# A change to a kernel

A Trainium2 kernel in Tile. Each change is traced through the code before it is run; then its result is given, and at the end why.

## The inputs

From the reference program:

~~~python
D_MODEL = 2048
BATCH = 1
SEQ = 512
DEPTH = 1
DEC_BATCH = 8
DEC_SEQ = 16
PAST_LEN = 512
CHUNK = 64
Q_BLOCK = 128
FOX_HEADS = 8
FOX_HEAD_DIM = 128
FOX_WIDTH = FOX_HEADS * FOX_HEAD_DIM
GDN_HEADS = 8
GDN_DK = 128
GDN_DV = 128
GDN_KEY_WIDTH = GDN_HEADS * GDN_DK
GDN_VAL_WIDTH = GDN_HEADS * GDN_DV
GDN_CONV_CH = 2 * GDN_KEY_WIDTH + GDN_VAL_WIDTH
CONV_W = 4
PLE_DIM = 256
LN_EPS = 1e-5
RMS_EPS = 1e-6
FOX_SCALE = FOX_HEAD_DIM ** -0.5
GDN_SCALE = GDN_DK ** -0.5
DEEPNORM_ALPHA = (2 * DEPTH) ** 0.25
DEEPNORM_BETA = (8 * DEPTH) ** -0.25
SEGMENTS = (FOX_WIDTH, FOX_WIDTH, FOX_WIDTH, FOX_HEADS, FOX_WIDTH,
            GDN_CONV_CH, GDN_HEADS, GDN_HEADS, GDN_VAL_WIDTH,
            D_MODEL, D_MODEL)
SPLIT_IDX = tuple(int(i) for i in np.cumsum(SEGMENTS)[:-1])
N_IN = int(sum(SEGMENTS))
kernel_name = 'fox_gdn_parallel_streaming_encoder'
~~~

The reference program's inputs, by name, type and shape:

~~~text
x_prompt: float32 [1, 512, 2048]
x_sample: float32 [8, 16, 2048]
cache_fox_k: float32 [1, 8, 512, 8, 128]
cache_fox_v: float32 [1, 8, 512, 8, 128]
cache_fox_logf: float32 [1, 8, 512, 8]
state_gdn_conv: float32 [1, 8, 3, 3072]
state_gdn: float32 [1, 8, 8, 128, 128]
p_prompt: float32 [1, 1, 512, 256]
p_sample: float32 [1, 8, 16, 256]
w_in: float32 [1, 2048, 12312]
fox_f_bias: float32 [1, 8]
gdn_conv_w: float32 [1, 4, 3072]
gdn_a_log: float32 [1, 8]
gdn_dt_bias: float32 [1, 8]
gdn_norm_w: float32 [1, 128]
w_out_fox: float32 [1, 1024, 2048]
w_out_gdn: float32 [1, 1024, 2048]
w_out: float32 [1, 2048, 2048]
ln_g: float32 [1, 2048]
ln_b: float32 [1, 2048]
w_pl_proj: float32 [1, 256, 2048]
w_pl_gate: float32 [1, 2048, 2048]
pl_norm_w: float32 [1, 2048]
~~~

## The kernel

This version passes the check below. Parts that the changes do not touch are left out, as marked.

~~~python
from collections import deque
from contextlib import ExitStack
import numpy as np
import concourse.bass as bass
import concourse.tile as tile
from concourse import mybir
F32 = mybir.dt.float32
F32R = mybir.dt.float32r
BF16 = mybir.dt.bfloat16
I32 = mybir.dt.int32
AF = mybir.ActivationFunctionType
ALU = mybir.AluOpType
AX = mybir.AxisListType
P = 128
DM = 2048
T = 640
NPT = 512
HALF = 320
# ... lines 19 to 27 left out
RMS_EPS = 1e-6
# ... lines 29 to 34 left out
def bcast(row_ap, n, reps):
    return bass.AP(row_ap.tensor, row_ap.offset, [[0, reps], [1, n]])
def body(x):
    return x[:, x.shape[-1] - HALF:]
class Kernel:
# ... lines 40 to 50 left out
    def __init__(self, tc, ins, outs):
        self.clock, self.busy, self.wrote, self.paced = 0.0, [0.0, 0.0, 0.0], {}, False
        self.tc, self.nc, self.i, self.o = tc, tc.nc, ins, outs
        self.lanes, self.every = [], 2
# ... lines 55 to 80 left out
    def watch(self, gen):
        b = list(self.busy)
        n = next(gen) or 1
# ... lines 84 to 87 left out
    def lane(self, dry=False):
        q = {"gens": deque(), "wake": 0, "t": 0.0, "dry": dry}
        self.lanes.append(q)
        return q
    def tick(self):
        self.now += 1
        for q in self.lanes:
            if q["gens"] and q["wake"] <= self.now and q["t"] <= self.clock and (
                    q["dry"] or not self.paced or (self.now % self.every == 0 and self.banks_free())):
                self.step(q)
    def step(self, q):
        while q["gens"]:
            try:
                n, q["t"] = self.watch(q["gens"][0])
                q["wake"] = self.now + n
                return
            except StopIteration:
                q["gens"].popleft()
    def until(self, cond):
        while not cond():
            self.clock += 0.88
            self.tick()
    def par(self, *gens):
        live = [[g, 0, 0.0] for g in gens]
        while live:
# ... lines 113 to 131 left out
    def zt(self, shape, tag, bufs=1, name=None):
        return self.zp.tile(shape, F32, tag=tag, name=name or tag, bufs=bufs)
# ... lines 134 to 145 left out
    def plan(self):
# ... lines 147 to 150 left out
        while c < n:
            if c in self.short:
                for x in ("S2", "b"):
                    self.wsums[c, x] = self.tc.dram_tile([P, 1024], F32, name=f"ws{c}{x}")
# ... lines 155 to 160 left out
            if c in self.later:
                for x in ("S1", "S2", "b", "S3"):
                    self.wsums[c, x] = self.tc.dram_tile([P, 1024], F32, name=f"ws{c}{x}")
# ... lines 164 to 168 left out
            if self.PAIR0 <= c < self.PAIR0 + self.PAIRS * 2:
                self.halves += [(c, 0, "wr", 4), (c + 1, 0, "wr", 4), (c + 1, 1, "sr", 3), (c, 1, "wr", 3)]
                o = [("p", (c, 0), 0),
                     ("s", (c, "S1"), (c + 1, 0), (c + 1, 1), ALU.add),
                     ("s", (c, "S2"), (c, "S1"), (c, 0), ALU.subtract),
                     ("p", (c, "S2"), 1),
                     ("s", (c + 1, 0), (c, 0), (c + 1, 0), ALU.subtract),
                     ("p", (c, 1), 2),
                     ("s", (c, "S2"), (c, 1), (c, "S2"), ALU.subtract),
# ... lines 178 to 185 left out
            cs = range(c, c + (2 if c == 0 else 1))
            for p in range(4):
                for x in cs:
# ... lines 189 to 191 left out
            c += len(cs)
# ... lines 193 to 209 left out
    def weight_sums(self, tiles, pairs, waits):
        nc = self.nc
        q = tiles[0].shape[-1]
        if len(waits) > 3:
            yield waits[3]
        for c in self.later[pairs]:
            w, short = self.i["w"], c in self.short
            size = 512 if short else 1024
            for p in range(0, size, q):
                sl = slice(p, min(p + q, size))
                up = slice(sl.start + 512, sl.stop + 512)
                b, d, a, e = (t[:, 0:sl.stop - p] for t in tiles)
                src = [w[2 * c + 1][:, sl], w[2 * c + 1][:, up], w[2 * c][:, sl], w[2 * c][:, up]] if short else \
                    [w[2 * c + 2 + i % 2 - i // 2 * 2][:, sl] for i in range(4)]
                for t, x in zip((b, d, a, e), src):
                    nc.sync.dma_start(out=t, in_=x)
                yield waits[0]
                for n, (o, x, y, op) in enumerate(((d, b, d, ALU.add), (b, a, b, ALU.subtract), (a, d, a, ALU.subtract),
                                                   (e, e, a, ALU.subtract))):
                    nc.gpsimd.tensor_tensor(out=o, in0=x, in1=y, op=op)
                    if n == 1:
                        yield 1
                yield waits[1]
                for x, t in (("S1", d), ("b", b), ("S2", a), ("S3", e)):
                    o = {"S1": "S2", "S3": "b"}.get(x, x) if short else x
                    nc.sync.dma_start(out=self.wsums[c, o][:, sl if o == x else up], in_=t)
                yield waits[2]
# ... lines 237 to 249 left out
    def w_piece(self):
# ... lines 251 to 258 left out
        nc.vector.tensor_tensor(out=lo, in0=src, in1=hi.bitcast(F32), op=ALU.subtract)
# ... lines 260 to 272 left out
    def wk(self, c, k):
        hi, lo = self.wq[c, k // 4]
        s = slice((k % 4) * P, (k % 4) * P + P)
        return hi[:, s], lo[:, s]
    def split(self, src):
# ... lines 278 to 281 left out
        nc.vector.tensor_tensor(out=lo, in0=src, in1=hi.bitcast(F32), op=ALU.subtract)
        return hi, lo
    def split_scaled(self, src, g, pair):
# ... lines 285 to 288 left out
        nc.gpsimd.tensor_tensor(out=lo[:, 0:2], in0=pair, in1=hi[:, 0:2].bitcast(F32), op=ALU.subtract)
        nc.scalar.mul(hi[:, 2:], src, g)
        nc.vector.scalar_tensor_tensor(out=lo[:, 2:], in0=src, scalar=g, in1=hi[:, 2:].bitcast(F32), op0=ALU.mult,
                                       op1=ALU.subtract)
# ... lines 293 to 325 left out
    def wide(self, banks, fin, after=None):
# ... lines 327 to 329 left out
        for s in range(16):
# ... lines 331 to 333 left out
            for t, ps in enumerate(banks):
                if t:
                    self.w_ahead()
                sl = slice(t * P, (t + 1) * P)
# ... lines 338 to 346 left out
    def pair(self, xf, fin, each=None, uv=None, half=False):
# ... lines 348 to 350 left out
        u, v = uv or (self.zt([P, HALF], "u"), self.zt([P, HALF], "v"))
        banks = {}
        def run(i, form, bank, more=False):
# ... lines 354 to 357 left out
            for k in range(last + 1):
# ... lines 359 to 361 left out
                if half and ((c, i), 0) not in self.wq:
                    self.until(lambda: (self.w_ahead(), ((c, i), 0) in self.wq)[1])
                wh, wl = self.wq[(c, i), k // 4]
                w = slice((k % 4) * P, (k % 4) * P + P)
# ... lines 366 to 417 left out
    def rows(self, small):
# ... lines 419 to 424 left out
        for hf in range(2):
            nc.vector.tensor_copy(out=sm[:, hf * HALF:(hf + 1) * HALF], in_=small[hf][:, 0:HALF])
# ... lines 427 to 486 left out
        nc.vector.tensor_tensor(out=self.gtl, in0=gp[:, 0:40].rearrange("p (a b) -> p a b", b=8),
                                in1=self.colT[:, :, 8:16], op=ALU.subtract)
# ... lines 489 to 494 left out
    def sfx(self):
# ... lines 496 to 499 left out
        nc.vector.tensor_tensor_scan(out=lf, data0=self.ones[0:64, 0:1].to_broadcast([64, NPT]), data1=lf,
# ... lines 501 to 512 left out
    def load_bias(self, h):
# ... lines 514 to 516 left out
        self.nc.sync.dma_start(out=nbd, in_=bass.AP(self.sfd.tensor, self.sfd[h * 8].offset,
# ... lines 518 to 529 left out
    def fox(self, h, q, k):
# ... lines 531 to 543 left out
        def parts(x, n, tag):
# ... lines 545 to 547 left out
            nc.vector.tensor_tensor(out=lo, in0=x, in1=hi.bitcast(F32), op=ALU.subtract)
# ... lines 549 to 554 left out
        yield from self.par(self.fox_dec(h, q, k), self.fox_pro(h, q, k, qp, kp, sg))
    def fox_dec(self, h, q, k):
# ... lines 557 to 568 left out
        xd = self.zt([P, T], "xd")
        cq = self.colT[:, 4, h:h + 1]
        nc.vector.scalar_tensor_tensor(out=xd[:, 0:NPT], in0=nbd, scalar=cq, in1=s1, op0=ALU.subtract, op1=ALU.add)
        nc.vector.scalar_tensor_tensor(out=xd[:, NPT:T], in0=nb[:, NPT:T], scalar=cq, in1=s2[:, 0:P],
                                       op0=ALU.subtract, op1=ALU.add)
        nc.vector.tensor_tensor(out=xd[:, NPT:T], in0=xd[:, NPT:T], in1=self.cb[:, C_MD:C_MD + P], op=ALU.add)
# ... lines 575 to 579 left out
        yield from self.softmax(xd, T)
        yield 2
        pt = self.dps()
        for c in range(4):
            nc.tensor.transpose(pt[:, c * P:(c + 1) * P], xd[:, c * P:(c + 1) * P], self.ident)
# ... lines 585 to 589 left out
        nc.tensor.transpose(pt[:, 0:P], xd[:, NPT:T], self.ident)
# ... lines 591 to 593 left out
        while self.qkdone[0] < h:
# ... lines 595 to 607 left out
        self.on = self.zt([P, P], "sq", 1, "on")
# ... lines 609 to 614 left out
    def fox_out(self, h, sg, og):
# ... lines 616 to 618 left out
        nc.vector.tensor_tensor(out=og[:, NPT:T], in0=pt[:, 0:P], in1=sg[:, NPT:T], op=ALU.mult)
        nc.sync.dma_start(out=self.ogd[h], in_=og)
        self.outdone = h
        yield 2
    def fox_pro(self, h, q, k, qp, kp, sg):
# ... lines 624 to 627 left out
        def scores(i):
# ... lines 629 to 632 left out
            else:
                self.mm3(s[:, 0:w], [x[:, (i - 1) * P:i * P] for x in qp], kp, slice(0, w), True, True)
            xs = self.zt([P, NPT], "xs", 2)
            nc.vector.scalar_tensor_tensor(out=xs[:, 0:w], in0=nb[:, 0:w], scalar=self.colT[:, i, h:h + 1],
                                           in1=s[:, 0:w], op0=ALU.subtract, op1=ALU.add)
            nc.vector.tensor_tensor(out=xs[:, i * P:w], in0=xs[:, i * P:w], in1=self.cb[:, C_MP:C_MP + P], op=ALU.add)
            return xs
        xs, pT, og = [scores(0)], None, None
        def output(i):
# ... lines 642 to 646 left out
            sl = slice(i * P, (i + 1) * P)
            nc.vector.tensor_tensor(out=og[:, sl], in0=ops[:, 0:P], in1=sg[:, sl], op=ALU.mult)
# ... lines 649 to 656 left out
        def rest():
# ... lines 658 to 662 left out
            self.ends["gens"].append(self.fox_out(h, sg, og))
        for i in range(4):
            if i:
                if i == 2:
                    while self.outdone < h - 1:
                        yield 2
                    og = self.zt([P, T], "og")
# ... lines 670 to 675 left out
                self.qkdone[0] = h
            yield from self.softmax(xs[i], P * (i + 1))
            yield 2
        self.chunks["gens"].append(rest())
    def scale_e(self, re):
        nc = self.nc
        tags, e = [("kt", 3), ("vr", 3), ("lt", 2), ("qk", 3)], {}
        def load(n):
            e[n] = self.zt([P, T], *tags[n % 4], "es")
            nc.sync.dma_start(out=e[n], in_=self.ed[n])
# ... lines 686 to 693 stand in the diff
            nc.vector.scalar_tensor_tensor(out=e[n], in0=e[n], scalar=self.plw[:, n:n + 1], in1=re, op0=ALU.mult,
                                           op1=ALU.mult)
            yield 2
            nc.sync.dma_start(out=self.es[n], in_=e[n])
        yield 2
        self.scaled = True
    def strip_evac(self, ps, ct):
        nc = self.nc
        st = self.zt([P, SW], "strip")
        nc.gpsimd.memset(st[:, 0:3], 0.0)
# ... lines 704 to 709 left out
    def conv_silu(self, strip, ct, h, c, dst):
# ... lines 711 to 727 left out
        while self.done[c] < h - (2, 1, 3)[c]:
# ... lines 729 to 737 left out
    def gdn(self, h, kq, v):
        nc, cb = self.nc, self.cb
        while not self.scaled or self.chdone < h - 3 or min(self.ready) < h:
# ... lines 741 to 744 left out
        kt = self.zt([P, 5, P], "kt", 3)
        vr = self.zt([P, 5, P], "vr", 3)
        pk, pd = self.sps(), self.sps()
        for t in range(4):
            nc.tensor.transpose(pk[:, t * P:(t + 1) * P], kq[:, 0, t * P:(t + 1) * P], self.ident)
        nc.tensor.transpose(pd[:, 0:P], kq[:, 0, NPT:T], self.ident)
        nc.tensor.transpose(pd[:, P:2 * P], v[:, NPT:T], self.ident)
        nc.tensor.transpose(pd[:, 2 * P:3 * P], kq[:, 1, NPT:T], self.ident)
        nc.scalar.copy(out=kt[:, 0:4, :], in_=pk.rearrange("p (a b) -> p a b", b=P))
        nc.scalar.copy(out=kt[:, 4, :], in_=pd[:, 0:P])
        nc.scalar.copy(out=vr[:, 4, :], in_=pd[:, P:2 * P])
# ... lines 756 to 759 left out
        for x, p in ((v, pv), (kq[:, 1, :], pq)):
# ... lines 761 to 763 left out
        nc.scalar.copy(out=vr[:, 0:4, :], in_=pv.rearrange("p (a b) -> p a b", b=P))
# ... lines 765 to 769 left out
        for t in range(5):
            nc.scalar.activation(junk, kt[:, t, :], AF.Square, accum_out=ss[:, t:t + 1])
        dt = self.zt([P, 5, P], "dt")
        for t in range(5):
            m = C_DP if t < 4 else C_DD
            nc.vector.scalar_tensor_tensor(out=dt[:, t, :], in0=gr[:, t * P:(t + 1) * P],
                                           scalar=self.colT[:, t, 8 + h:9 + h], in1=cb[:, m:m + P],
                                           op0=ALU.subtract, op1=ALU.add)
# ... lines 778 to 781 left out
        nc.vector.tensor_single_scalar(ss, ss, RMS_EPS, op=ALU.add)
        r = self.rsqrt(ss, 10, "rr")
        cs = self.zt([P, 5, 5], "cs", 4)
        rk = r[:, 0:5]
        nc.vector.tensor_tensor(out=cs[:, 3, :], in0=rk, in1=self.gtl[:, :, h], op=ALU.mult)
        nc.vector.tensor_tensor(out=cs[:, 0, :], in0=ss[:, 0:5], in1=rk, op=ALU.mult)
        nc.vector.tensor_tensor(out=cs[:, 2, :], in0=rk, in1=self.ecol[:, :, 8 + h], op=ALU.mult)
        nc.vector.tensor_tensor(out=cs[:, 1, :], in0=cs[:, 2, :], in1=rk, op=ALU.mult)
        nc.vector.tensor_single_scalar(cs[:, 4, :], r[:, 5:10], GDN_SCALE, op=ALU.mult)
        yield 2
        for t in range(5):
            nc.scalar.mul(kt[:, t, :], kt[:, t, :], cs[:, 3, t:t + 1])
        for t in range(5):
            nc.scalar.mul(vr[:, t, :], vr[:, t, :], cs[:, 0, t:t + 1])
        yield 2
        while self.merged < h - 2:
            yield
        lt = self.zt([P, 5, P], "lt", 2)
        qk = self.zt([P, 5, P], "qk", 3)
        for t0 in (0, 2, 4):
            pp = self.sps()
            for t in range(t0, min(t0 + 2, 5)):
                o = (t - t0) * 256
                x = slice(t * P, (t + 1) * P)
                nc.tensor.matmul(pp[:, o:o + 256].rearrange("p (a b) -> p a b", a=2), kq[:, 0, x], kq[:, :, x],
                                 start=True, stop=True)
            yield 2
            for t in range(t0, min(t0 + 2, 5)):
                o = (t - t0) * 256
                nc.vector.scalar_tensor_tensor(out=lt[:, t, :], in0=pp[:, o:o + P], scalar=cs[:, 1, t:t + 1],
                                               in1=dt[:, t, :], op0=ALU.mult, op1=ALU.mult)
                nc.vector.scalar_tensor_tensor(out=qk[:, t, :], in0=pp[:, o + P:o + 256], scalar=rk[:, t:t + 1],
                                               in1=dt[:, t, :], op0=ALU.mult, op1=ALU.mult)
            yield (2 if t0 < 4 else 1)
        nc.vector.tensor_tensor(out=gr, in0=gr, in1=kq[:, 1, :], op=ALU.mult)
        self.done[0] = h
        self.blocks["gens"].append(self.gdn_blocks(h, kq, lt, qk, gr, kt, vr, cs))
    def gdn_blocks(self, h, kq, lt, qk, qg, kt, vr, cs):
        nc = self.nc
        for a in range(4):
# ... lines 822 to 850 stand in the diff
        st = self.zt([P, 8, P], "st")
        nc.sync.dma_start(out=st, in_=self.i["st"][h])
        for src, pad in ((kq[:, 0, NPT:T], self.kpad), (qg[:, NPT:T], self.gpad)):
            for par in range(2):
                nc.gpsimd.tensor_copy(
                    out=pad.rearrange("p (j two) c -> p j two c", two=2)[:, :, par, 16 * par:16 * par + 16],
                    in_=src.rearrange("p (j two c) -> p j two c", two=2, c=16)[:, :, par, :])
        dd = [slice(32 * a, 32 * a + 32) for a in range(4)]
        for a in range(4):
            nc.gpsimd.tensor_copy(out=uu[dd[a], :, dd[a]], in_=u0[dd[a], :, :])
        yield from self.par(self.gdn_pro(h, kq, lt, qk, qg, kt, vr, cs, u0),
                            self.gdn_dec(h, qk, kt, vr, cs, st))
        self.chdone = h
        self.ends["gens"].append(self.gdn_out(h, self.ob, cs))
    def gdn_out(self, h, ob, cs):
        nc = self.nc
        sg = self.zt([P, T], "og")
# ... lines 868 to 870 left out
        for t in range(5):
            nc.scalar.activation(junk, ob[:, t, :], AF.Square, accum_out=ms[:, t:t + 1])
        yield 2
        rqs = cs[:, 4, :]
        nc.vector.tensor_tensor(out=ms, in0=ms, in1=rqs, op=ALU.mult)
        nc.vector.tensor_tensor(out=ms, in0=ms, in1=rqs, op=ALU.mult)
        nc.vector.tensor_scalar(out=ms, in0=ms, scalar1=1.0 / P, scalar2=RMS_EPS, op0=ALU.mult, op1=ALU.add)
# ... lines 878 to 880 left out
        for t in range(5):
            nc.scalar.mul(ob[:, t, :], ob[:, t, :], f[:, t:t + 1])
        yield (10 if h < 7 else 3)
        og = sg
        po = self.sps()
        for t in range(4):
            nc.tensor.transpose(po[:, t * P:(t + 1) * P], ob[:, t, :], self.ident)
        nc.vector.scalar_tensor_tensor(out=og[:, 0:NPT], in0=po, scalar=self.nw, in1=sg[:, 0:NPT],
                                       op0=ALU.mult, op1=ALU.mult)
        po = self.sps()
        nc.tensor.transpose(po[:, 0:P], ob[:, 4, :], self.ident)
        nc.vector.scalar_tensor_tensor(out=og[:, NPT:T], in0=po[:, 0:P], scalar=self.nw, in1=sg[:, NPT:T],
                                       op0=ALU.mult, op1=ALU.mult)
        yield 2
        if h < 7:
            nc.sync.dma_start(out=self.ogd[8 + h], in_=og)
        else:
            self.last = og
        self.gdone = h
# ... lines 900 to 906 stand in the diff
            for j in range(4):
                nc.tensor.matmul(pd[32 * j:32 * j + 32, 0:P], self.kpad[:, 2 * j + par, :], st[:, 2 * j + par, :],
                                 start=(par == 0), stop=(par == 1))
        rp = self.zt([P, P], "sq", 4, "rp")
        nc.vector.scalar_tensor_tensor(out=rp, in0=pd[:, 0:P], scalar=self.negc[:, 4, h:h + 1], in1=vr[:, 4, :],
                                       op0=ALU.mult, op1=ALU.add)
        yield 4
        pd = self.sps()
        nc.tensor.matmul(pd[:, 0:P], self.uu[:, 4, :], rp, start=True, stop=True)
        vn = self.zt([P, P], "vnd")
        nc.scalar.mul(vn, pd[:, 0:P], cs[:, 2, 4:5])
        vm = self.zt([P, 2, P], "vm")
        nc.gpsimd.tensor_tensor(out=vm, in0=vn[:, None, :].to_broadcast([P, 2, P]),
                                in1=cb[:, C_EO:C_EO + 2, None].to_broadcast([P, 2, P]), op=ALU.mult)
# ... lines 921 to 926 left out
        nc.tensor.matmul(pd[:, 0:P], qk[:, 4, :], vn, start=False, stop=True, skip_group_check=True)
        nc.scalar.copy(out=ob[:, 4, :], in_=pd[:, 0:P])
        yield 2
        for j0 in (0, 2):
            pd = [self.sps(), self.sps()]
            for j, p in zip((j0, j0 + 1), pd):
                g = slice(32 * j, 32 * j + 32)
                nc.tensor.matmul(p[:, 0:2 * P].rearrange("p (a b) -> p a b", b=P), kt[g, 4, :], vm[g],
# ... lines 935 to 942 left out
    def gdn_pro(self, h, kq, lt, qk, qg, kt, vr, cs, u0):
        nc, uu = self.nc, self.uu
        m0 = self.zt([P, 4, 32], "m0")
        nc.vector.transpose(out=m0, in_=u0[:, 0:4, :])
# ... lines 947 to 951 left out
        for t in range(4):
            for a in (0, 64):
                nc.tensor.matmul(px[a + 32:a + 64, 32 * t:32 * t + 32], lt[a:a + 32, t, a + 32:a + 64],
# ... lines 955 to 960 left out
        for t in range(4):
            nc.tensor.matmul(px[32:64, 32 * t:32 * t + 32], u0[32:64, t, :], xx[32:64, t, :], start=True, stop=True)
# ... lines 963 to 965 left out
        for t in range(4):
            for a in (0, 64):
                nc.tensor.matmul(pu[a:a + 32, 32 * t:32 * t + 32], xx[a + 32:a + 64, t, :], u0[a + 32:a + 64, t, :],
# ... lines 969 to 974 left out
        for t in range(4):
            nc.tensor.matmul(px[64:128, t * 64:(t + 1) * 64], lt[0:64, t, 64:128], t1[:, t, :], start=True, stop=True)
        self.merged = h
# ... lines 978 to 987 left out
        for t in range(4):
            tl = slice(t * P, (t + 1) * P)
            if s is None:
                rp = vr[:, t, :]
            else:
                pd = self.sps()
                nc.tensor.matmul(pd[:, 0:P], kq[:, 0, tl], s, start=True, stop=True)
# ... lines 995 to 997 left out
                nc.vector.scalar_tensor_tensor(out=rp, in0=pd[:, 0:P], scalar=self.negc[:, t, h:h + 1],
                                               in1=vr[:, t, :], op0=ALU.mult, op1=ALU.add)
# ... lines 1000 to 1003 left out
            nc.scalar.mul(vn, pd[:, 0:P], cs[:, 2, t:t + 1])
            yield 2
            pd = self.sps()
            nc.tensor.matmul(pd[:, 0:P], kt[:, t, :], vn, start=True, stop=True)
# ... lines 1008 to 1014 left out
            if s is not None:
                nc.tensor.matmul(po[:, 0:P], qg[:, tl], s, start=True, stop=False)
            nc.tensor.matmul(po[:, 0:P], qk[:, t, :], vn, start=(s is None), stop=True)
            nc.scalar.copy(out=self.ob[:, t, :], in_=po[:, 0:P])
# ... lines 1019 to 1024 left out
    def run(self, ctx):
        nc, tc = self.nc, self.tc
        nc.push_inst_callback(self.saw)
        ctx.callback(nc.pop_inst_callback)
        self.cst = ctx.enter_context(tc.tile_pool(name="cst", bufs=1))
        self.xp = ctx.enter_context(tc.tile_pool(name="xp", bufs=KT))
        self.wp = ctx.enter_context(tc.tile_pool(name="wp", bufs=2))
        self.ps = ctx.enter_context(tc.tile_pool(name="ps", bufs=4, space=bass.MemoryType.PSUM))
        dr = tc.dram_tile
        self.ogd = [dr([P, T], F32, name=f"ogd{i}") for i in range(16)]
# ... lines 1035 to 1041 stand in the diff
        self.sgf = [dr([P, T], F32, name=f"sgf{i}") for i in range(2 * H)]
        self.sgd = self.sgf[H:]
        self.qkd = {(h, i): dr([P, T], F32, name=f"qkd{h}{i}") for h in (0, *self.APART) for i in range(2)}
        self.vd = dr([5, P, 1024], F32, name="vd")
        self.kc, self.vc, self.bias = {}, {}, {}
        self.plan()
        self.col = 0
        self.op = [None] * KT
# ... lines 1050 to 1056 stand in the diff
                with tc.tile_pool(name="zs", bufs=1) as self.zp:
                    self.front(work)
                with tc.tile_pool(name="zf", bufs=1) as self.zp:
                    self.phase_fox(work)
            with tc.tile_pool(name="ps2g", bufs=4, space=bass.MemoryType.PSUM) as self.ps2, \
                    tc.tile_pool(name="cs2", bufs=1) as c2, tc.tile_pool(name="zg", bufs=1) as self.zp:
                self.cvst = c2.tile([P, 24, 24], F32, name="cvst")
                nc.sync.dma_start(out=self.cvst, in_=self.i["conv"])
                self.tails = c2.tile([P, 24, 27], F32, name="tails")
                self.nbanks = 4
                self.phase_gdn(conv, work)
            with tc.tile_pool(name="ps2b", bufs=4, space=bass.MemoryType.PSUM) as self.ps2, \
                    tc.tile_pool(name="zb", bufs=1) as self.zp:
                self.tail()
    def values(self, g, temp, after=None):
# ... lines 1072 to 1082 left out
    def front(self, work):
# ... lines 1084 to 1110 left out
        small = [self.sps(), self.sps()]
        def each(s):
# ... lines 1113 to 1116 left out
            if s == 9:
                self.consts2()
                work["gens"].append(self.sfx())
        def after(s):
            if s + 2 < KT:
                self.op[s + 2] = self.split(raws[s + 2])
            if s % 4 == 3:
                for hf in range(2):
                    for j in range(4):
                        kk = s - 3 + j
                        nc.tensor.matmul(small[hf][32 * j:32 * j + 32, 0:HALF], wsm[:, kk, :],
# ... lines 1128 to 1130 left out
        for c, x in enumerate(self.spare):
            for hf in range(2):
                sl = slice(hf * HALF, (hf + 1) * HALF)
# ... lines 1134 to 1141 left out
        work["gens"].append(self.rows(small))
        xa, xb = slice(0, HALF), slice(HALF, T)
        xf = {n: [] for n in ("X11", "X21", "X22", "T1", "T2", "T3", "T4")}
        def parts(src, hi, lo):
            nc.scalar.copy(out=hi, in_=src)
            nc.vector.tensor_tensor(out=lo, in0=src, in1=hi.bitcast(F32), op=ALU.subtract)
        def sums(k):
# ... lines 1149 to 1151 left out
            for out, x, y, op in ((b[:, xb], b[:, xb], a[:, xb], ALU.subtract), (a[:, xb], a[:, xb], a[:, xa], ALU.subtract),
                                  (a[:, xa], b[:, xb], a[:, xa], ALU.add), (b[:, xa], b[:, xa], a[:, xa], ALU.subtract)):
# ... lines 1154 to 1170 left out
        self.values(0, temp, lambda s: sums(s // 2) if s % 2 == 0 else None)
        th, late, soon = self.spare[0], deque(), deque()
        def gates(x, hf, z, u=None):
# ... lines 1174 to 1178 left out
            def close(n=self.ng + x):
                self.until(lambda: not work["gens"])
# ... lines 1181 to 1227 left out
            def close(h=self.APART[n - self.NG - 2 - self.FRONT // 2]):
                if x == 0:
                    nc.scalar.mul(o, o, FOX_SCALE)
                nc.sync.dma_start(out=self.qkd[h, x], in_=m[x])
                if x:
                    nc.sync.dma_start(out=self.o["fk"][h], in_=m[x])
            if u is not None:
                late.append(close)
        self.ng = 0
        def weights():
# ... lines 1238 to 1244 stand in the diff
            tiles = []
            def back(i, k):
                if (i, k) in ((0, 4), (1, 0)):
                    q = late if i else soon
                    while q:
                        q.popleft()()
                if not last:
                    return
                if i == 5 and k == 0:
# ... lines 1254 to 1267 left out
        while late:
            late.popleft()()
        self.until(lambda: not self.sums["gens"])
    def phase_fox(self, work):
        nc = self.nc
        self.qpad = self.zt([P, 8, 32], "qpad")
        self.ppad = self.zt([P, 4, 8, 32], "ppad")
        nc.gpsimd.memset(self.qpad, 0.0)
        nc.gpsimd.memset(self.ppad, 0.0)
        self.foxdone = self.outdone = self.decdone = -1
        self.qkdone = [-1, -1]
        def head(h, *a):
            yield from self.fox(h, *a)
# ... lines 1281 to 1287 stand in the diff
            if h in self.BETWEEN:
                self.mcol("eacc")
            for c in range(2):
                stored = (h, c) in self.qkd
                if not stored:
                    acc = self.column()[0]
                self.until(lambda: min(self.qkdone) >= h - 2)
                x = self.zt([P, T], "qk"[c], 2)
                qk.append(x)
                if stored:
                    nc.sync.dma_start(out=x, in_=self.qkd[h, c])
                    continue
                for hf in range(2):
                    sl = slice(hf * HALF, (hf + 1) * HALF)
# ... lines 1302 to 1307 left out
            work["gens"].append(head(h, *qk))
# ... lines 1309 to 1314 left out
        def after(s):
            if s in (12, 14):
# ... lines 1317 to 1320 left out
                nc.vector.tensor_tensor(out=lo, in0=src, in1=hi.bitcast(F32), op=ALU.subtract)
# ... lines 1322 to 1325 left out
        self.until(lambda: not self.sums["gens"])
        nc.sync.dma_start(out=self.sqd, in_=self.eacc)
    def mcol(self, tag, **kw):
        nc = self.nc
        acc = self.column(**kw)[0]
        m = self.zt([P, T], tag, 1, "m")
        for hf in range(2):
            nc.scalar.activation(m[:, hf * HALF:(hf + 1) * HALF], acc[hf], AF.Tanh, scale=0.5)
        nc.sync.dma_start(out=self.md[self.nm], in_=m)
        self.nm += 1
    def phase_gdn(self, conv, work):
# ... lines 1337 to 1346 stand in the diff
        self.kpad = self.zt([P, 8, 32], "kpad")
        self.gpad = self.zt([P, 8, 32], "gpad")
        for x in (self.uu, self.t1[0:64], self.kpad, self.gpad):
            nc.gpsimd.memset(x, 0.0)
# ... lines 1351 to 1357 stand in the diff
            for c in range(3):
                acc = self.column()[0]
                kq = kqs[:, h % 3:4 + h % 2:3 + h % 2 - h % 3]
                if c == 1:
                    v = self.zt([P, T], "v")
                self.until(lambda: self.untapped == 0)
                ct = 8 * (0, 2, 1)[c] + h
                self.untapped += 1
                stp = self.strip_evac(acc, ct)
                conv["gens"].append(self.conv_silu(stp, ct, h, c, v if c == 1 else kq[:, 1 - c // 2, :]))
            if h == 7:
                self.every = 1
            work["gens"].append(self.gdn(h, kq, v))
# ... lines 1371 to 1374 left out
        def load(k, tag, to=raw):
            to[k] = self.zt([P, {"ws": 684, "lanes": 1024}.get(tag, T)], tag, 3 if tag in ("kt", "vr", "qk", "gr") else 2 if tag == "lt" else 1,
# ... lines 1377 to 1381 left out
        def each1(s):
            if s == 8:
                self.until(lambda: not conv["gens"])
# ... lines 1385 to 1392 left out
        def after(s):
            if due and due[0][0] <= self.now and due[0][1] <= s:
                take()
            if s == 8:
                conv["gens"].append(forms())
        xa, xb = slice(0, HALF), slice(HALF, T)
# ... lines 1399 to 1402 left out
        def form_sums(k, step):
            a, b = fr[2 * k], fr[2 * k + 1]
            for o, x, y, op in ((b[:, xb], b[:, xb], a[:, xb], ALU.subtract), (a[:, xb], a[:, xb], a[:, xa], ALU.subtract),
                                (a[:, xa], b[:, xb], a[:, xa], ALU.add), (b[:, xa], b[:, xa], a[:, xa], ALU.subtract)):
                nc.vector.tensor_tensor(out=o, in0=x, in1=y, op=op)
            yield step
        def form_splits(k, step):
# ... lines 1410 to 1414 left out
            for t, sl in ((t1, xb), (t2, xa)):
                nc.scalar.copy(out=t[:, xa], in_=a[:, sl])
                nc.vector.tensor_tensor(out=t[:, xb], in0=a[:, sl], in1=t[:, xa].bitcast(F32), op=ALU.subtract)
# ... lines 1418 to 1424 left out
        def forms():
            while self.sums["gens"]:
                yield 1
            load2(0, "ws")
            while self.done[0] < 7:
# ... lines 1430 to 1433 left out
            yield from form_sums(0, 3)
            while self.op is not nop or due:
                yield 1
            load2(3, "sg")
            yield from form_splits(0, 3)
            load2(4, "ws")
            load2(5, "dt")
            yield from form_sums(1, 3)
            yield from form_splits(1, 3)
            load2(6, "v")
            load2(7, "sg")
            for k in (2, 3):
                yield from form_sums(k, self.FREE)
                yield from form_splits(k, self.FREE)
# ... lines 1448 to 1451 left out
        self.nf = 0
        def kept(ps):
            t = self.zt([P, T], ("strip", "cy")[self.nf % 2], 1, "fx")
            for hf in range(2):
                nc.scalar.copy(out=t[:, hf * HALF:(hf + 1) * HALF], in_=ps[hf])
            nc.sync.dma_start(out=self.fd[self.nf], in_=t)
            self.nf += 1
        for n in range(self.PLAIN):
            def each(s):
                while n == 0 and due and (due[0][0] <= self.now or order[due[0][1]] <= s):
# ... lines 1462 to 1468 stand in the diff
                return
            if x == 0 and hf == 0:
                fx[0] = self.zt([P, T], "strip", 1, "fx")
            o = fx[x][:, hf * HALF:(hf + 1) * HALF]
            if u is None:
                nc.scalar.copy(out=o, in_=z)
            else:
                nc.vector.tensor_tensor(out=o, in0=u, in1=z, op=ALU.add)
                late.append((self.nf + x, fx.pop(x)))
        def store():
            while late:
                i, t = late.popleft()
                nc.sync.dma_start(out=self.fd[i], in_=t)
        again = dict(zip(range(8, 15), ("dt", "v", "kt", "vr", "lt", "qk", "gr")))
        for n in range(self.PLAIN, 8):
            def each(i, k):
                if (i, k) == (1, 3):
                    store()
                if n in (5, 6) and k == 0 and i in (2, 3, 4, 5):
                    x = 4 * n - 14 + i
                    if x < 15:
                        self.until(lambda: self.gdone >= x - 8)
# ... lines 1491 to 1498 left out
            self.pair(xf, kept2, each, uv=(uv, fx[1][:, xb]), half=True)
            self.nf += 2
        store()
        self.until(lambda: self.gdone == 7)
        nop[15] = self.split(self.last)
        self.until(lambda: self.gdone == 7 and not self.sums["gens"])
# ... lines 1505 to 1513 left out
    def e_evac(self, n, ps):
        nc = self.nc
        if n == 0:
            self.until(lambda: self.decdone == 7 and not self.sums["gens"])
            self.eacc = self.zt([P, T], "eacc")
            tiles = [self.zt([P, 1024], *x, "e")[:, 0:T] for x in (("kc", 4), ("kc", 4), ("ws", 1), *[("vc", 4)] * 4)]
# ... lines 1520 to 1532 left out
    def rstd(self, acc1, acc2, eps, out, new, free, mean=None):
        nc = self.nc
        a, b = slice(0, HALF), slice(HALF, T)
        w = []
        for acc in (acc1, acc2):
            if acc is None:
                continue
            pp = self.sps()
            for g in range(4):
                nc.tensor.matmul(pp[32 * g:32 * g + 32, 0:160], self.ones[:, 0:32], acc[:, g * 160:(g + 1) * 160],
                                 start=True, stop=True)
            w.append(pp)
        yield 1
        t, ym = new(), new()
        v, m, y = (t[:, 160 * i:160 * i + 160] for i in range(3))
        if acc1 is not None:
            nc.vector.tensor_single_scalar(m, w[0][:, 0:160], 1.0 / DM, op=ALU.mult)
            for sl in (a, b):
                pp = self.sps()
                nc.tensor.matmul(pp[:, 0:HALF], self.ones, acc1[:, sl], start=True, stop=True)
                nc.scalar.mul(mean[:, sl], pp[:, 0:HALF], -1.0 / DM)
            nc.vector.tensor_tensor(out=m, in0=m, in1=m, op=ALU.mult)
            nc.vector.tensor_single_scalar(m, m, eps, op=ALU.subtract)
            nc.vector.scalar_tensor_tensor(out=v, in0=w[1][:, 0:160], scalar=1.0 / DM, in1=m, op0=ALU.mult,
                                           op1=ALU.subtract)
        else:
            nc.vector.tensor_scalar(out=v, in0=w[0][:, 0:160], scalar1=1.0 / DM, scalar2=eps, op0=ALU.mult,
                                    op1=ALU.add)
        self.rsqrt(v, 160, "rq", m, y)
        yf = ym
        ym = yf.rearrange("p (a b) -> p a b", b=160)
        nc.vector.tensor_tensor(out=ym, in0=y[:, None, :].to_broadcast([P, 4, 160]),
                                in1=self.cb[:, C_G4:C_G4 + 4, None].to_broadcast([P, 4, 160]), op=ALU.mult)
        yield 7
        for sl in (a, b):
            pp = self.sps()
            nc.tensor.matmul(pp[:, 0:HALF], self.ones, yf[:, sl], start=True, stop=True)
            nc.scalar.copy(out=out[:, sl], in_=pp[:, 0:HALF])
        free(t)
        free(yf)
        yield 1
    def tail(self):
        nc = self.nc
        a, b = slice(0, HALF), slice(HALF, T)
        tt = nc.vector.tensor_tensor
        slots, where = deque(range(34)), {}
# ... lines 1579 to 1601 left out
        tw, ab, tf, held = {}, {}, {}, {}
        def form(name, k, x):
# ... lines 1604 to 1606 left out
            tt(out=lo, in0=x, in1=hi.bitcast(F32), op=ALU.subtract)
            xf[name][k] = hi, lo
            return t
        def sums1(k):
            x, y = ab[k] = mg[2 * k], mg[2 * k + 1]
            w = tw[k] = new()
            tt(out=w[:, a], in0=x[:, b], in1=x[:, a], op=ALU.subtract)
            tt(out=w[:, b], in0=y[:, b], in1=x[:, b], op=ALU.subtract)
# ... lines 1615 to 1620 left out
        def forms(k, *names):
            for n in names:
                if n == "T4":
                    tt(out=tw[k][:, a], in0=ab[k][1][:, a], in1=ab[k][0][:, b], op=ALU.subtract)
# ... lines 1625 to 1633 left out
        def even7():
# ... lines 1635 to 1637 left out
            for n, (name, sl) in enumerate((("X11", a), ("T2", b))):
                nc.scalar.copy(out=hi[:, sl], in_=x[:, sl])
                tt(out=lo[:, sl], in0=x[:, sl], in1=hi[:, sl].bitcast(F32), op=ALU.subtract)
# ... lines 1641 to 1650 left out
        for u in range(8):
# ... lines 1652 to 1672 left out
            def after(s):
                if u == 7 and s in (6, 14):
                    odds(s // 14)
                if u == 7 and s == 12:
                    next(last7)
            self.column(groups=((0, 8), (8, 16)), base=8, each=each, after=after, done=gated)
        r = [None] * 16
        uv, acc1, acc2, cmean = new(wide=True), None, None, None
# ... lines 1681 to 1683 left out
        def center(n):
            tt(out=r[n], in0=r[n], in1=cmean, op=ALU.subtract)
# ... lines 1686 to 1698 left out
        def store():
            while pend:
# ... lines 1701 to 1721 left out
        first = deque([(0, 1, lambda: sums1(7)), (0, 2, lambda: next(last7))])
# ... lines 1723 to 1739 left out
        for m in range(8):
            def each(i, k):
                nonlocal acc2, cmean
                if m == 0:
                    while first and first[0][:2] <= (i, k):
# ... lines 1745 to 1762 left out
            self.pair(xf, fin, each, uv=(uv[:, a], uv[:, b]))
# ... lines 1764 to 1766 left out
        self.cut = slice(0, HALF + 2), slice(HALF + 2, T + 2)
        rs, nmd, el = new(), cmean, {}
        def norm():
            yield 16
            yield from self.rstd(acc1, acc2, 4.0 * LN_EPS, rs, new, free, nmd)
            free(acc1)
            free(acc2)
        self.work["gens"].append(norm())
# ... lines 1775 to 1787 left out
        def gate(n, hf, ps, cut):
            sl = slice(max(cut[hf].start - 2, 0), cut[hf].stop - 2)
# ... lines 1790 to 1797 left out
        def out(n):
# ... lines 1799 to 1807 left out
            self.ends["gens"].append(put(n))
# ... lines 1809 to 1812 left out
        def ystore(n, sl=slice(0, T)):
# ... lines 1814 to 1816 left out
        def flush(n):
            if n == 0:
                self.until(lambda: not self.work["gens"])
            for hf in range(2):
                gate(n, hf, acc[n][hf], cut)
            self.work["gens"].append(out(n))
        ta, tb = slice(0, HALF), slice(HALF, T)
        g1, g2 = slice(0, HALF + 2), slice(HALF + 2, T + 4)
        xf = {n: [None] * 8 for n in ("X11", "X21", "X22", "T1", "T2", "T3", "T4")}
        tw, t2 = {}, {}
        def sums(k):
# ... lines 1828 to 1835 left out
            tt(out=w2[:, ta], in0=w1[:, tb], in1=w1[:, ta], op=ALU.subtract)
            stt(out=w2[:, tb], in0=y[:, tb], scalar=go, in1=w1[:, tb], op0=ALU.mult, op1=ALU.subtract)
            tt(out=z, in0=w2[:, tb], in1=w1[:, ta], op=ALU.add)
            stt(out=w1[:, ta], in0=y[:, ta], scalar=go, in1=z, op0=ALU.mult, op1=ALU.subtract)
# ... lines 1840 to 1842 left out
        def gform(k, name):
# ... lines 1844 to 1853 left out
            tt(out=body(lo), in0=src, in1=body(hi).bitcast(F32), op=ALU.subtract)
# ... lines 1855 to 1859 left out
        def second(k):
# ... lines 1861 to 1863 left out
            tt(out=lo, in0=src, in1=hi.bitcast(F32), op=ALU.subtract)
# ... lines 1865 to 1870 left out
        for k in range(6):
            todo += [lambda k=k: sums(k)] + [lambda k=k, x=x: gform(k, x) for x in ("T3", "T1", "T4")]
        todo += [lambda: sums(6), lambda: sums(7)]
# ... lines 1874 to 1877 left out
        for n in range(G):
            def each(s):
# ... lines 1880 to 1890 left out
                if n and s == (13 if n == 1 else 3):
                    flush(n - 1)
                    self.work["gens"].append(skip(n))
# ... lines 1894 to 1897 left out
            if n == 0:
                self.work["gens"].append(skip(0))
# ... lines 1900 to 1943 left out
        def ahead(n, sl):
            o = th[n][:, sl]
            nc.vector.scalar_tensor_tensor(out=o, in0=nmd[:, sl], scalar=gb[n][:, 0:1], in1=body(uv[:, g1]),
                                           op0=ALU.mult, op1=ALU.add)
            mul(n, sl)
        def finish(z):
            o, p = th[14][:, tb], uv[:, g1][:, 0:HALF]
# ... lines 1951 to 1957 left out
        full = slice(0, T)
        for n0 in range(G, 16, 2):
# ... lines 1960 to 1975 left out
            def each(i, k):
                if n0 == G:
                    while rest and rest[0][:2] <= (i, k):
# ... lines 1979 to 1985 left out
            self.pair(xf, gfin, each, uv=(uv[:, g1], uv[:, g1.stop:g1.stop + HALF]))
# ... lines 1987 to 1989 left out
def _consts():
# ... lines 1991 to 1993 left out
    same = blk[:, None] == blk[None, :]
    le = i[None, :] <= i[:, None]
    cb[:, C_ID:C_ID + P] = np.eye(P)
# ... lines 1997 to 2011 left out
    eye = np.zeros((20, 4, 8, 32), np.float32)
    for c in range(4):
        for j in range(8):
            eye[:, c, j, 8 * c + j] = 1.0
    return cb, smask, eye.reshape(80, 256)
def _layout(a):
# ... lines 2018 to 2031 left out
    m_ = iter(m[nf + 3:])
# ... lines 2033 to 2035 left out
    rest = iter(m[nf:nf + 3])
    for h in range(1, H):
        bl += [next(rest) for _ in range(h in Kernel.BETWEEN)]
# ... lines 2039 to 2044 left out
    for h in range(H):
        bl += [gq[h], gv[h], gk[h]]
        bl += [next(m_) for _ in range(Kernel.FILL[h])]
# ... lines 2048 to 2084 left out
    cb, smask, eye = _consts()
    arr = {"w": w, "xT": x.T.reshape(KT, P, T), "pT": pp.T.reshape(2, P, T),
           "wsm": wsm.reshape(KT, P, 32).transpose(1, 0, 2), "kc": kc, "vc": vc, "lfr": lfr, "conv": conv,
           "st": a["state_gdn"][0].transpose(1, 2, 0, 3), "cvec": cvec, "rowb": rowb, "cb": cb, "smask": smask,
           "eye": eye}
# ... lines 2090 to 2092 left out
def kernel(**inputs):
    import concourse.bacc as _bacc
    from concourse.bass_utils import run_bass_kernel_spmd as _run
# ... lines 2096 to 2119 left out
~~~

## The check

Each version is built for the chip and then run in the instruction-level simulator with its race detector on. The run must end, and the outputs must be finite and agree with the reference within bounds. A version can fail by a data race, a semaphore race, a deadlock, NaN or inf, wrong values, a read of memory that it has not written, or a refusal by the build. The simulator fills memory that was never written with NaN and refuses most reads of bytes that still belong to an earlier tile. Tile gives a tile its slot at its first write; tiles of one tag take their slots in the order in which the code first writes them, while other ready work may be reordered; a deadlock over slots is found when the kernel is built.

## Change 1, to the kernel above

~~~diff
--- before.py
+++ after.py
@@ -686,8 +686,8 @@
         yield 12
         for n in range(4):
             load(n)
-        small = iter(("og", "ob"))
-        yield from self.rstd(None, re, RMS_EPS, re, lambda: self.zt([P, T], next(small), 1, "rt"), lambda t: None)
+        small = iter((("og", 1), ("ob", 2)))
+        yield from self.rstd(None, re, RMS_EPS, re, lambda: self.zt([P, T], *next(small), "rt"), lambda t: None)
         for n in range(16):
             if n + 4 < 16:
                 load(n + 4)
@@ -822,29 +822,35 @@
             sl = slice(32 * a, 32 * a + 32)
             nc.sync.dma_start(out=self.ld[:, a].rearrange("t j i -> j t i"), in_=lt[sl, :, sl])
         yield 5
+        x = self.zt([80, 8, 32], "sx")
+        nc.sync.dma_start(out=x.rearrange("p c i -> p (c i)"), in_=self.i["eye"])
         lanes = self.zt([80, 32, 32], "lanes")
         nc.sync.dma_start(out=lanes.rearrange("p j i -> p (j i)"),
                           in_=bass.AP(self.ld.tensor, self.ld.offset, [[1024, 20], [0, 4], [1, 1024]]))
         yield 5
-        x = self.zt([80, 8, 32], "sx")
         tmp = self.zt([80, 8, 32], "sx2")
         for j in range(31):
             n = 31 - j
-            xo = self.eye if j == 0 else x
-            nc.gpsimd.tensor_tensor(out=tmp[:, :, 0:n], in0=xo[:, :, j:j + 1].to_broadcast([80, 8, n]),
+            nc.gpsimd.tensor_tensor(out=tmp[:, :, 0:n], in0=x[:, :, j:j + 1].to_broadcast([80, 8, n]),
                                     in1=lanes[:, j:j + 1, j + 1:32].to_broadcast([80, 8, n]), op=ALU.mult)
-            nc.gpsimd.tensor_tensor(out=x[:, :, j + 1:32], in0=xo[:, :, j + 1:32], in1=tmp[:, :, 0:n], op=ALU.subtract)
-            if j == 0:
-                nc.gpsimd.tensor_copy(out=x[:, :, 0:1], in_=self.eye[:, :, 0:1])
+            nc.gpsimd.tensor_tensor(out=x[:, :, j + 1:32], in0=x[:, :, j + 1:32], in1=tmp[:, :, 0:n], op=ALU.subtract)
             if j % 2 == 1:
                 yield -1
-        nc.sync.dma_start(out=self.xd, in_=x.rearrange("p c i -> p (c i)"))
+        self.inv = h
+        while self.fed < h - 2:
+            yield
+        nc.sync.dma_start(out=self.xd[h % 2], in_=x.rearrange("p c i -> p (c i)"))
+        self.feeds["gens"].append(self.gdn_feed(h, kq, lt, qk, qg, kt, vr, cs))
+    def gdn_feed(self, h, kq, lt, qk, qg, kt, vr, cs):
+        nc = self.nc
         yield 5
         while self.chdone < h - 2:
             yield 2
         u0 = self.zt([P, 5, 32], "u0", 2)
-        nc.sync.dma_start(out=u0, in_=bass.AP(self.xd.tensor, self.xd.offset, [[32, P], [4096, 5], [1, 32]]))
-        yield 4
+        xd = self.xd[h % 2]
+        nc.sync.dma_start(out=u0, in_=bass.AP(xd.tensor, xd.offset, [[32, P], [4096, 5], [1, 32]]))
+        self.fed = h
+        yield 7
         self.chunks["gens"].append(self.gdn_chunks(h, kq, lt, qk, qg, kt, vr, cs, u0))
     def gdn_chunks(self, h, kq, lt, qk, qg, kt, vr, cs, u0):
         nc, uu = self.nc, self.uu
@@ -900,7 +906,7 @@
         yield
     def gdn_dec(self, h, qk, kt, vr, cs, st):
         nc, cb = self.nc, self.cb
-        self.ob = ob = self.zt([P, 5, P], "ob")
+        self.ob = ob = self.zt([P, 5, P], "ob", 2)
         yield 9
         pd = self.sps()
         for par in range(2):
@@ -1035,7 +1041,7 @@
         self.md = [dr([P, T], F32, name=f"md{i}") for i in range(32)]
         self.ed = [dr([P, T], F32, name=f"ed{i}") for i in range(16)]
         self.ld = dr([5, 4, 32, 32], F32, name="ld")
-        self.xd = dr([80, 256], F32, name="xd")
+        self.xd = [dr([80, 256], F32, name=f"xd{i}") for i in range(2)]
         self.sqd = dr([P, T], F32, name="sqd")
         self.es = [dr([P, T], F32, name=f"es{i}") for i in range(16)]
         self.rr = [dr([P, T], F32, name=f"rr{i}") for i in range(16)]
@@ -1050,7 +1056,7 @@
         self.cut = slice(0, HALF), slice(HALF, T)
         self.nm = 0
         work, conv, self.ends = self.lane(), self.lane(True), self.lane()
-        self.blocks, self.chunks, self.sums = self.lane(True), self.lane(), self.lane(True)
+        self.blocks, self.feeds, self.chunks, self.sums = self.lane(True), self.lane(True), self.lane(), self.lane(True)
         self.work = work
         with tc.manual_schedule():
             with tc.tile_pool(name="ps2f", bufs=3, space=bass.MemoryType.PSUM) as self.ps2:
@@ -1238,7 +1244,7 @@
             while work["gens"]:
                 yield 1
             ws = self.zt([P, T], "nb", 1, "ws"), self.spare[1]
-            yield from self.weight_sums([t[:, x:x + 256] for t in ws for x in (0, 256)], slice(0, 12), (6, 4, 2))
+            yield from self.weight_sums([t[:, x:x + 256] for t in ws for x in (0, 256)], slice(0, 11), (6, 4, 2))
         self.sums["gens"].append(weights())
         for n in range(self.PAIRS):
             last = n == self.PAIRS - 1
@@ -1281,7 +1287,7 @@
             self.foxdone = h
         self.vn = {}
         ws = self.zt([P, 1024], "ws")
-        self.sums["gens"].append(self.weight_sums([ws[:, x:x + 256] for x in range(0, 1024, 256)], slice(12, 14),
+        self.sums["gens"].append(self.weight_sums([ws[:, x:x + 256] for x in range(0, 1024, 256)], slice(11, 13),
                                                   (9, 7, 5, 20)))
         for h in range(H):
             qk = []
@@ -1337,10 +1343,8 @@
         nc = self.nc
         re = self.zt([P, T], "dt", 1, "re")
         nc.sync.dma_start(out=re, in_=self.sqd)
-        self.eye = self.zt([80, 8, 32], "eye")
-        nc.sync.dma_start(out=self.eye.rearrange("p c i -> p (c i)"), in_=self.i["eye"])
         ws = self.zt([P, 684], "ws")
-        self.sums["gens"].append(self.weight_sums([ws[:, x:x + 171] for x in range(0, 684, 171)], slice(14, None),
+        self.sums["gens"].append(self.weight_sums([ws[:, x:x + 171] for x in range(0, 684, 171)], slice(13, None),
                                                   (8, 6, 4)))
         self.uu = self.zt([P, 5, P], "uu")
         self.t1 = self.zt([P, 4, 64], "t1")
@@ -1351,7 +1355,7 @@
         kqs = self.zt([P, 5, T], "kqs")
         self.ready, self.done = [-1] * 3, [-1] * 3
         self.gdone = -1
-        self.scaled, self.chdone, self.merged = False, -1, -1
+        self.scaled, self.chdone, self.merged, self.fed, self.inv = False, -1, -1, -1, -1
         self.ends["gens"].append(self.scale_e(re))
         self.untapped = 0
         for h in range(H):
@@ -1462,7 +1466,8 @@
                     take()
             self.column(groups=((0, 8), (8, 16)), base=0, each=each, done=kept)
         self.until(lambda: len(xf["X11"]) == 4)
-        uv = self.zt([P, HALF], "gth", 1, "u")
+        self.until(lambda: self.inv == 7)
+        uv = self.zt([P, 1024], "lanes", 1, "u")[:, 0:HALF]
         fx, late = {}, deque()
         def kept2(x, hf, z, u=None):
             if (x, hf) == (1, 1):
~~~

### Trace

1. The hunks in order.
- `scale_e`: the second temporary of `rstd` takes tag "ob" with 2 slots; "og" stays at 1.
- `gdn_blocks`: `x` (tag "sx") is loaded from `self.i["eye"]` by DMA and updated in place; the `j == 0` case goes; `self.inv = h`; a wait on `self.fed`; the store goes to `self.xd[h % 2]`; the rest moves to `gdn_feed` on lane `feeds`.
- `gdn_dec`: "ob" gets 2 slots.
- `run`: two DRAM tiles `xd0`, `xd1`; new dry lane `feeds`.
- `weight_sums` slices become 0:11, 11:13, 13:None.
- `phase_gdn`: `self.eye` is dropped; `fed` and `inv` start at -1.
- `uv` moves from tag "gth" to tag "lanes", after `until(self.inv == 7)`.

2. Tag "ob". `zt(shape, tag, bufs, name)` receives `("ob", 2, "rt")` in `scale_e` and `("ob", 2)` in `gdn_dec`, so both printed users agree on 2. Slot size is max(640×4, 5×128×4) = 2560 B. `gdn_chunks` passes `self.ob` to `gdn_out` right after `par`, as before. With two slots, `ob` of head h+1 no longer waits for `gdn_out(h)`; that removes a wait over slots and adds none. Whether a left-out line uses "ob" with another count cannot be seen.

3. Space in `zg`. "ob" adds 2560 B. "eye" frees 8×32×4 = 1024 B. "lanes" is 32×32×4 = 4096 B and `[P, 1024]` fp32 is also 4096 B, so it does not grow; `load` already sizes "lanes" at 1024 columns. Tag "gth" may or may not shrink; any other users are left out. Net growth is at most 1536 B per partition; the total cannot be formed.

4. The in-place recurrence. The DMA writes all 80×256 values of `x`; `eye.reshape(80, 256)` matches `"p c i -> p (c i)"`. At j = 0, n = 31: `tmp[:, :, 0:31] = x[:, :, 0] * lanes[:, 0, 1:32]`, then `x[:, :, 1:32] -= tmp`. Column 0 keeps the eye value, which the removed `tensor_copy` used to supply. At j = 15 column 15 is read and 16:32 written; at j = 30, n = 1, column 31. Output and `in0` are the same slice, all operands are SBUF on partitions 0 to 79, legal for GpSimd. The values equal the old ones.

5. Slot of "sx". One slot; the first write of `x` for head h+1 is now a DMA on the sync queue. Can it wait on something queued behind it? Its release needs the last subtraction of head h and the store `out=self.xd[h % 2]`. Lane `blocks` steps only `gens[0]`, so `gdn_blocks(h)` has emitted both before `gdn_blocks(h+1)` begins. No cycle arises there.

6. DRAM `xd` with two buffers. Reads: `u0` from `xd[h % 2]`, followed by `self.fed = h`. Writes wait for `self.fed >= h - 2`.
- h = 0: -1 < -2 false, writes xd0. h = 1: -1 < -1 false, writes xd1.
- h = 2: needs fed ≥ 0, so the read of xd0 by head 0 is already emitted.
- h = 7: needs fed ≥ 5; head 5 read xd1 before the overwrite is emitted.
The read of head h is emitted after its write, since `gdn_feed` is appended after the store. The Trainium skill, in "DMA: Bandwidth & Descriptors", states that two DMAs on one queue are not ordered, so the order must come from Tile's dependencies on the DRAM tile; the program order they follow is the correct one in each case above. The hand-built pattern reaches 127×32 + 4×4096 + 31 = 20479, the last element of 80×256 = 20480.

7. DRAM `ld`, one buffer. Head h+1 writes it only after `gdn_blocks(h)` ends, and the `lanes` read of head h lies inside that generator. Each head reads its own blocks.

8. Waits among generators. `gdn_feed(h)` waits on `chdone >= h - 2`; `gdn_blocks(h)` on `fed >= h - 2`. Feed 0 and 1 need nothing; chunks 0 sets chdone = 0, which frees feed 2; and so on to 7. Each wait points to a lower head, so emission ends. A bare `yield` gives `None or 1` = 1 in `watch`. `u0` has 2 slots and is written only after `chdone >= h - 2`, when `gdn_pro(h-2)` has emitted its reads. `lt` is read by `gdn_blocks` and `gdn_pro` as before, and `merged` still gates its two slots.

9. `uv` on tag "lanes". Is the slot free when `uv` is first written? `self.inv = 7` is set after the j = 30 multiply of head 7, the last read of the last `lanes` tile, so every accessor is emitted earlier. `until` ticks all lanes; `gdn(7)` is on `work` and appends `gdn_blocks(7)`, so `inv` reaches 7. `[:, 0:HALF]` gives [128, 320], the old shape.

10. A possible other user of "lanes". `load(k, tag)` can place a tile of 1024 columns on this tag; no printed call names it. The printed `again` list names dt, v, kt, vr, lt, qk and gr, not "lanes", so the reloads during the pair loop do not compete with `uv`. An earlier "lanes" tile has to follow `gdn_blocks(7)` or precede it already in the passing code; if one were still read by the pair loop, `uv` would deadlock, and no printed line shows such a read. `until(len(xf["X11"]) == 4)` places `form_splits` of all four k ahead of `uv`.

11. The weight-sum slices. 0:11, 11:13 and 13:None cover `self.later` without gap or overlap, as 0:12, 12:14, 14:None did. Entry 11 moves from `front` to `phase_fox`, entry 13 from `phase_fox` to `phase_gdn`. Chunking is generic: q = 256 gives 4 trips over 1024; q = 171 gives p = 0, 171, ..., 855 with the last slice 855:1024 of width 169; for a short entry 0, 171, 342:512. Is either sum now read before it is written? Both end phases with `until(not self.sums["gens"])`, so entry 11 is complete by the end of `phase_fox` and entry 13 by the end of `phase_gdn`, and entry 13 is first in its generator, ahead of entry 14. The printed `pair` call in `phase_gdn` comes after `forms`, whose first line is `while self.sums["gens"]`, and `until(len(xf["X11"]) == 4)`. The definition of `later` and the readers of `wsums` are left out.

12. `yield 7` in place of `yield 4`, and the dry lane, shift only when instructions are emitted. No PSUM tile and no new engine operand beyond step 4 is added.

13. Weighing. No printed line gives a fault. Remaining exposure lies in unprinted parts: the 1536 B of growth, a hidden "lanes" tile, and the readers of the delayed sums. The riskiest new access is the overwrite of `self.xd[h % 2]` while head h−2 still needs it, closed by `while self.fed < h - 2` together with `self.fed = h` after the `u0` load; the next is `uv` in the "lanes" slot, closed by `until(lambda: self.inv == 7)`. The forecast is that this version passes.

Verdict before the run: it passes the check (chance of passing: 66 in 100).

### Result

The version passed the check.

## Why change 1 passed

A near version deadlocked:

~~~text
DeadlockException: Deadlock detected!
Tile ob_14713 (needed by I-15028, InstTensorCopy from kernel.py::931) is waiting for a slot of tag 'ob' (without tag= or offset=, a tile's tag is its name) of pool 'zg' (bufs=1); all of that tag's slots are held by ob_13690.
Tile s_15071 (needed by I-15072, InstMatmult from kernel.py::894) is waiting for a slot of tag 's' (without tag= or offset=, a tile's tag is its name) of pool 'ps2g' (bufs=4); all of that tag's slots are held by s_15018, s_15049, s_15050, s_15065.
If the tiles on a line above must be live at the same time, raise bufs= for their tag or give some of them another tag.
[cut]
~~~

From that version to this one (the hunks that bear on the fault; 5 others are left out):

~~~diff
--- before.py
+++ after.py
@@ -687,6 +687,6 @@
         for n in range(4):
             load(n)
-        small = iter(("og", "ob"))
-        yield from self.rstd(None, re, RMS_EPS, re, lambda: self.zt([P, T], next(small), 1, "rt"), lambda t: None)
+        small = iter((("og", 1), ("ob", 2)))
+        yield from self.rstd(None, re, RMS_EPS, re, lambda: self.zt([P, T], *next(small), "rt"), lambda t: None)
         for n in range(16):
             if n + 4 < 16:
@@ -904,5 +907,5 @@
     def gdn_dec(self, h, qk, kt, vr, cs, st):
         nc, cb = self.nc, self.cb
-        self.ob = ob = self.zt([P, 5, P], "ob")
+        self.ob = ob = self.zt([P, 5, P], "ob", 2)
         yield 9
         pd = self.sps()
~~~

The weakest place was tag "ob". The new `feeds` lane likely lets `gdn_chunks` of head h+1 be emitted while `gdn_out(h)` still sits in `yield (10 if h < 7 else 3)`. No printed wait orders the next `ob` behind it.

The near version had one slot. `ob_14713`, needed by I-15028, which is `nc.scalar.copy(out=ob[:, 4, :], in_=pd[:, 0:P])`, waited for `ob_13690`, likely the previous head's tile. Its last reader, `nc.tensor.transpose(po[:, 0:P], ob[:, 4, :], self.ident)` in `gdn_out`, is I-15072, and it waited for `s_15071`. All four slots of 's' were held, one likely by the `pd` that the blocked copy drains. How the other three were stuck depends on left-out lines. Under `tc.manual_schedule()` each engine issues its instructions in the order written, so ScalarE evacuations behind that copy cannot pass it.

The deciding rule comes from the message: tiles of one tag that must be live together need that many slots, or another tag for some of them. `self.zt([P, 5, P], "ob", 2)` supplies them, and `("ob", 2)` in `scale_e` matches.

The original kernel passed with one slot, likely because the single `blocks` lane delayed the next head until `gdn_out` was emitted; no printed line enforces that. The second slot as the only change: not run. The simulator pass settles nothing about the chip.

The trace in hindsight. Step 2 held the deciding line, noting that `ob` of head h+1 "no longer waits for `gdn_out(h)`", but treated it as a bonus and never tied it to the four 's' slots. Step 12 set aside the shifted emission, which likely makes that slot necessary. Step 13 ranked `self.xd[h % 2]` first; the near run failed on "ob". No step tested `ob` of head h+2 against `gdn_out(h)`.

Steps 2, 3, 10 and 11 rested on left-out lines. The pass settles their doubts for this build: the growth of at most 1536 B fits, no hidden "ob" or "lanes" user blocks, and the delayed sums are written before they are read.

To carry over. When a change lets the next head be emitted earlier under `tc.manual_schedule()`, check each one-slot tag: if the new tile's first write drains a PSUM tile and the old tile's last reader still needs a slot of that PSUM tag, all of whose slots can be held by then, the build can deadlock; a second slot, another tag for one of the tiles or an explicit wait can avoid it.
